# A change to a kernel

A Trainium2 kernel in Tile. Each change is traced through the code before it is run; then its result is given, and at the end why.

## The inputs

From the reference program:

~~~python
D_MODEL = 1024
BATCH = 1
SEQ = 512
DEPTH = 1
N_HEADS = 16
HEAD_DIM = 64
N_KV = 4
HPG = N_HEADS // N_KV
ATTN_DIM = N_HEADS * HEAD_DIM
KV_DIM = N_KV * HEAD_DIM
CMP_BLOCK = 32
CMP_STRIDE = 16
CMP_HIDDEN = 256
SEL_BLOCK = 64
N_SEL = 16
WINDOW = 512
Q_BLOCK = 128
FORCE_BONUS = 1e4
LRU_WIDTH = 1024
LRU_BLOCKS = 16
LRU_BW = LRU_WIDTH // LRU_BLOCKS
CONV_W = 4
LRU_C = 8.0
D_FF = -(-8 * D_MODEL // 768) * 256
IN_DIM = ATTN_DIM + 6 * KV_DIM + 3 * N_HEADS + 2 * LRU_WIDTH + 2 * D_MODEL
EPS = 1e-6
kernel_name = "hybrid_nsa_rglru_gated_block"
~~~

The reference program's inputs, by name, type and shape:

~~~text
x: float32 [1, 512, 1024]
norm1_g: float32 [1, 1024]
w_in: float32 [1, 1024, 6704]
q_norm_g: float32 [1, 64]
k_norm_g: float32 [1, 3, 64]
cmp_pos_k: float32 [1, 32, 64]
cmp_w1_k: float32 [1, 32, 64, 256]
cmp_b1_k: float32 [1, 256]
cmp_w2_k: float32 [1, 256, 64]
cmp_b2_k: float32 [1, 64]
cmp_pos_v: float32 [1, 32, 64]
cmp_w1_v: float32 [1, 32, 64, 256]
cmp_b1_v: float32 [1, 256]
cmp_w2_v: float32 [1, 256, 64]
cmp_b2_v: float32 [1, 64]
conv_w: float32 [1, 4, 1, 1024]
conv_b: float32 [1, 1024]
lru_wa: float32 [1, 16, 64, 64]
lru_ba: float32 [1, 1024]
lru_wi: float32 [1, 16, 64, 64]
lru_bi: float32 [1, 1024]
lru_lambda: float32 [1, 1024]
w_o_attn: float32 [1, 1024, 1024]
w_o_lru: float32 [1, 1024, 1024]
w_out: float32 [1, 1024, 1024]
norm2_g: float32 [1, 1024]
w_gate: float32 [1, 1024, 2816]
w_up: float32 [1, 1024, 2816]
w_down: float32 [1, 2816, 1024]
~~~

## The kernel

This version passes the check below. Parts that the changes do not touch are left out, as marked.

~~~python
import math
from contextlib import ExitStack
import concourse.bass as bass
import concourse.tile as tile
from concourse import mybir
from concourse._compat import with_exitstack
from concourse.masks import make_identity
F32 = mybir.dt.float32
F32R = mybir.dt.float32r
I32 = mybir.dt.int32
AF = mybir.ActivationFunctionType
OP = mybir.AluOpType
AX = mybir.AxisListType
PSUM = bass.MemoryType.PSUM
DRAM = bass.MemoryType.DRAM
P = 128
T = 512
D = 1024
NT = T // P
KT = D // P
NH = 16
NKV = 4
HD = 64
FF = 2816
FT = FF // P
NCMP = 31
BIG = 1e32
TAIL = 16.0
FILL_RATE = 2.55
EPS = 1e-6
C_LRUX = 2608
C_LRUG = 3632
C_MERGE = 4656
V_N1, V_N2, V_CW, V_CB, V_BA, V_BI, V_LAM, V_QG, V_KG, V_PK, V_PV = (
    0, 8, 16, 48, 56, 64, 72, 80, 81, 84, 100)
NVEC = 116
def cm(name, c0):
    return ("cols", name, ((c0, c0 + P),), 0, KT)
def cols(name, ranges, k0, nk):
    return ("cols", name, ranges, k0, nk)
K_COLS = ((1536, 1792), (2048, 2304))
V_COLS = ((1792, 2048),)
VG_COLS = ((2304, 2608),)
N_EARLY = 6
def w1_after(c):
    return [c] if c < 4 else [2 * c - 4, 2 * c - 3]
def weight_chunks():
    L = []
# ... lines 49 to 71 left out
def chunk_cols(key):
    if key[0] == "cols":
        return key[4] * sum(b - a for a, b in key[2])
    return 256 if key[0] == "w2" else 1024
@with_exitstack
def hybrid_block_kernel(ctx: ExitStack, tc: tile.TileContext, x: bass.AP, wpk: bass.AP,
                        vecs: bass.AP, rows: bass.AP, out: bass.AP):
    nc = tc.nc
    act, dve, pool, pe = nc.scalar, nc.vector, nc.gpsimd, nc.tensor
    ctx.enter_context(tc.manual_schedule())
    def open_pool(**kw):
        es = ExitStack()
        return es.enter_context(tc.tile_pool(reuse_waits="tile", **kw)), es
    def f(ap):
        return ap.bitcast(F32)
    const, _ = open_pool(name="const", bufs=1)
    ctx.enter_context(_)
    dram = ctx.enter_context(tc.tile_pool(name="spill", bufs=1, space=DRAM))
    hpool, _ = open_pool(name="hpool", bufs=16)
    ctx.enter_context(_)
    keys = weight_chunks()
# ... lines 93 to 96 left out
    class Weights:
        def __init__(self):
            self.loaded, self.cut_, self.used, self.stop = 0, 0, 0, len(keys)
            self.raw, self.parts = {}, {}
        def stage(self, pools, raws, los):
            self.pools, self.raws, self.los = pools, raws, los
        def load(self, upto):
            while self.loaded <= min(upto, len(keys) - 1):
                i = self.loaded
                n = chunk_cols(keys[i])
                raw = self.raws[i % len(self.raws)].tile([P, 1024], F32, tag="raw", name="raw", bufs=2)
                nc.sync.dma_start(raw[:, :n], bass.AP(tensor=wpk.tensor, offset=wpk.offset + offs[i],
                                                      ap=[[n, P], [1, n]]))
                self.raw[i] = raw[:, :n]
                self.loaded += 1
        def cut_steps(self, upto, on_hi=None, on_lo=None, n_steps=1):
            while self.cut_ <= min(upto, self.stop - 1):
# ... lines 114 to 117 left out
                if keys[i][0] == "w2":
                    hi, lo = [self.pools[1].tile([P, n], F32R, tag=m, name=m, bufs=1) for m in ("w2h", "w2l")]
                else:
                    hi = pool_.tile([P, 1024], F32R, tag="hi", name="whi")[:, :n]
                    lo = pool_.tile([P, 1024], F32R, tag="lo", name="wlo")[:, :n]
# ... lines 123 to 132 left out
        def cut(self, upto, **kw):
            for _ in self.cut_steps(upto, **kw):
                pass
        def get(self, key, k, ahead=1):
            i = self.used
            assert keys[i] == key, (keys[i], key)
            self.used += 1
            self.cut(i + ahead)
            self.load(i + ahead + 2)
            hi, lo = self.parts.pop(i)
            return [w.rearrange("p (k c) -> p k c", k=k) for w in (hi, lo)]
    W = Weights()
    def split(hi, lo, src):
        act.copy(hi, src)
        dve.tensor_tensor(out=lo, in0=src, in1=f(hi), op=OP.subtract)
    def split_scaled(hi, lo, src, g):
        act.activation(hi, src, AF.Copy, scale=g)
        dve.scalar_tensor_tensor(lo, src, g, f(hi), op0=OP.mult, op1=OP.subtract)
    def mm3(acc, a, b, start, stop):
        ah, al = a
        bh, bl = b
        pe.matmul(acc, lhsT=ah, rhs=bh, start=start, stop=False)
        pe.matmul(acc, lhsT=ah, rhs=bl, start=False, stop=False)
        pe.matmul(acc, lhsT=al, rhs=bh, start=False, stop=stop)
    def rsqrt_col(y, ss, scale, pool_, v0=None, w0=-0.5 * EPS):
        w = pool_.tile([P, 1], F32, tag="rcw", name="rcw")
        a = pool_.tile([P, 1], F32, tag="rca", name="rca")
        act.activation(a, ss, AF.Sqrt, bias=eps if v0 is None else v0, scale=scale)
        dve.tensor_scalar(w, ss, -0.5 * scale, w0, op0=OP.mult, op1=OP.add)
        dve.reciprocal(y, a)
        dve.tensor_scalar(a, y, y, w, op0=OP.mult, op1=OP.mult)
        dve.tensor_scalar(y, a, 1.5, y, op0=OP.add, op1=OP.mult)
    def rsqrt(y, ss, scale, n, pool_):
        v = pool_.tile([P, n], F32, tag="rsv", name="rsv")
        a = pool_.tile([P, n], F32, tag="rsa", name="rsa")
        act.activation(a, ss, AF.Sqrt, bias=eps, scale=scale)
        dve.tensor_scalar(v, ss, scale, EPS, op0=OP.mult, op1=OP.add)
        dve.reciprocal(y, a)
        dve.scalar_tensor_tensor(a, y, -0.5, y, op0=OP.mult, op1=OP.mult)
        dve.tensor_tensor(out=a, in0=a, in1=v, op=OP.mult)
        dve.scalar_tensor_tensor(y, a, 1.5, y, op0=OP.add, op1=OP.mult)
    def square_sum(src, dump, pool_):
        ss = pool_.tile([P, 1], F32, tag="nss", name="nss")
        act.activation(dump, src, AF.Square, accum_out=ss)
        return ss
    ps, ps_es = open_pool(name="ps", bufs=1, space=PSUM)
    PS = {"dense": 4, "s": 2, "t": 2}
    def bank(tag):
        return ps.tile([P, 512], F32, tag=tag, name="ps_" + tag, bufs=PS[tag])
    lru, lru_es = open_pool(name="lru", bufs=1)
    stage2, _ = open_pool(name="stage2", bufs=2, side="right")
    ctx.enter_context(_)
    stage, stage_es = open_pool(name="stage", bufs=3, side="right")
    five = (stage2, stage, stage, stage2, stage)
    W.stage(five, (stage2,), (dve,))
    xa, xa_es = open_pool(name="xa", bufs=2, side="right")
    xs = [xa.tile([P, D], F32, tag="x", name="xt", bufs=4) for _ in range(NT)]
    vec = const.tile([P, NVEC], F32, name="vec")
    def load_x(*ts):
        for t in ts:
            nc.sync.dma_start(xs[t], x[t * P:(t + 1) * P, :])
# ... lines 194 to 200 left out
    ident = const.tile([P, P], F32, name="ident")
    make_identity(nc, ident)
    tail = const.tile([P, 1], F32, name="tail")
    pool.memset(tail, -TAIL)
    eps = const.tile([P, 1], F32, name="eps")
    pool.memset(eps, EPS)
    warm = const.tile([P, 1], F32, name="warm")
    act.activation(warm, eps, AF.Sqrt)
    qg = const.tile([P, 1], F32, name="qg")
    c8 = const.tile([P, 8], F32, name="c8")
    c4 = const.tile([P, 8], F32, name="c4")
    hT = [(hpool.tile([P, T], F32R, tag="h", name="hth"), hpool.tile([P, T], F32R, tag="h", name="htl"))
          for _ in range(KT)]
    xn = lru.tile([P, NT, D], F32, tag="m", name="xn")
    def norm1_rows(t):
        y = xa.tile([P, 1], F32, tag="nsy", name="nsy")
        rsqrt_col(y, square_sum(xs[t], xn[:, t, :], xa), 1.0 / D, xa)
        dve.tensor_scalar(xn[:, t, :], xs[t], y, None, op0=OP.mult)
    def norm1_t(h):
        sl = slice(2 * h * P, 2 * h * P + 2 * P)
        for k in range(KT):
            pt = bank("t" if k % 2 else "s")[:, :2 * P]
            for j in range(2):
                pe.transpose(pt[:, j * P:(j + 1) * P], xn[:, 2 * h + j, k * P:(k + 1) * P], ident)
            split_scaled(hT[k][0][:, sl], hT[k][1][:, sl], pt, vec[:, V_N1 + k:V_N1 + k + 1])
    def mm_cm(acc, w, acts, sl=slice(0, T), between=None):
        wh, wl = w
        for k in range(KT):
            if between and k == KT // 2:
                between()
            mm3(acc[:, sl], (wh[:, k, :], wl[:, k, :]), [m[:, sl] for m in acts[k]], k == 0, k == KT - 1)
    def proj_cm(key, acts=None, tag="dense", **kw):
        w = W.get(key, KT, **kw)
        acc = bank(tag)
        mm_cm(acc, w, acts or hT)
        return acc
    lru_d = dram.tile([8, P, T], F32, name="lru_d")
    mg_d = dram.tile([16, P, T], F32, name="mg_d")
    gg = lru.tile([P, 8, T], F32, tag="gg", name="gg")
    av = lru.tile([P, 8, T], F32, tag="a", name="av")
    mv = lru.tile([P, 8, T], F32, tag="m", name="mv")
    tv = lru.tile([P, 8, T], F32, tag="ti", name="tv")
    def lt(dtype=F32, n=T):
        return lru.tile([P, 516], dtype, tag="lt", name="lt", bufs=9)[:, :n]
    def lru_consts():
        dve.tensor_scalar(qg, vec[:, V_QG:V_QG + 1], HD ** -0.5, None, op0=OP.mult)
        lam = vec[:, V_LAM:V_LAM + 8]
        e, s, s2, pz = [const.tile([P, 8], F32, name=f"lam{i}") for i in range(4)]
# ... lines 249 to 265 left out
    dm = const.tile([P, 512], F32, name="dm")
    cd = const.tile([P, NT, 32], F32, name="cd")
    valid = const.tile([P, NT], F32, name="valid")
    live = {}
    def lru_conv(c, acc):
        xb, xc = lt(n=T + 3), lt()
        pool.memset(xb[:, 0:3], 0.0)
        act.copy(xb[:, 3:T + 3], acc)
        cw = [vec[:, V_CW + 8 * j + c:V_CW + 8 * j + c + 1] for j in range(4)]
        dve.tensor_scalar(xc, xb[:, 0:T], cw[0], vec[:, V_CB + c:V_CB + c + 1], op0=OP.mult, op1=OP.add)
        for j in range(1, 4):
            dve.scalar_tensor_tensor(xc, xb[:, j:j + T], cw[j], xc, op0=OP.mult, op1=OP.add)
        live[c] = xc
    def lru_parts(c):
        xch, xcl = lt(F32R), lt(F32R)
        split(xch, xcl, live[c])
        live[c] = (live[c], xch, xcl)
    def lru_gates(c):
        xc, xch, xcl = live[c]
        pr, pi = bank("s"), bank("s")
        mm3(pr, (wa[0][:, c, :], wa[1][:, c, :]), (xch, xcl), True, True)
        mm3(pi, (wi[0][:, c, :], wi[1][:, c, :]), (xch, xcl), True, True)
        live[c] = (xc, pr, pi)
    def lru_coeffs(c):
# ... lines 290 to 295 left out
        act.activation(i, pi, AF.Sigmoid, bias=vec[:, V_BI + c:V_BI + c + 1])
        pool.tensor_scalar(nd, t_, 0.25, -0.25, op0=OP.mult, op1=OP.add)
        pool.tensor_scalar(e1, e1, math.exp(TAIL), 1.0, op0=OP.mult, op1=OP.add)
        dve.tensor_tensor(out=tv[:, c, :], in0=i, in1=xc, op=OP.mult)
        dve.tensor_tensor(out=nd, in0=e1, in1=nd, op=OP.mult)
# ... lines 301 to 303 left out
    def lru_scan(c):
        pool.tensor_tensor(out=tv[:, c, :], in0=tv[:, c, :], in1=mv[:, c, :], op=OP.mult)
        hs = live[c] = lt()
        dve.tensor_tensor_scan(hs, av[:, c, :], tv[:, c, :], 0.0, op0=OP.mult, op1=OP.add)
    def lru_out(c):
        lr = lt()
        pool.tensor_tensor(out=lr, in0=live.pop(c), in1=gg[:, c, :], op=OP.mult)
        nc.sync.dma_start(lru_d[c], lr)
    lo_half, hi_half = slice(0, 2 * P), slice(2 * P, T)
    acc3 = [bank("dense") for _ in range(3)]
    norm1_rows(0)
    norm1_rows(1)
    W.cut(0, on_lo=pool)
    norm1_t(0)
    first = [W.get(cm("w_in", C_LRUG), KT, ahead=0)]
# ... lines 319 to 323 left out
    consts = lru_consts()
    next(consts)
    first.append(W.get(cm("w_in", C_LRUG + P), KT, ahead=0))
    for a, w in zip(acc3, first):
# ... lines 328 to 341 left out
    for c in range(2, 8):
# ... lines 343 to 349 left out
        if c == 3:
            pool.iota(dm, pattern=[[-1, 512]], base=384, channel_multiplier=1,
                      allow_small_or_imprecise_dtypes=True)
            pool.iota(cd, pattern=[[P, NT], [-16, 32]], base=-31, channel_multiplier=1,
                      allow_small_or_imprecise_dtypes=True)
            pool.tensor_scalar(valid, cd[:, :, 0], 0.0, None, op0=OP.is_ge)
            for d in (dm, cd.rearrange("p t n -> p (t n)")):
                far = lt(n=d.shape[1])
                pool.tensor_scalar(far, d, 0.0, BIG, op0=OP.is_lt, op1=OP.mult)
                pool.tensor_tensor(out=d, in0=d, in1=far, op=OP.add)
    xa_es.close()
    bc, bc_es = open_pool(name="bc", bufs=2, side="right")
    bc2, bc2_es = open_pool(name="bc2", bufs=2, side="right")
    kvp = bc2.tile([P, 2, NKV, 256], F32, name="kvp", bufs=1)
    rowt = bc.tile([P, 640], F32, name="rowt", bufs=1)
    nc.sync.dma_start(rowt, rows[:, :640])
    def kv_evac(j, acc, copy):
        for gg2 in range(2):
            for par in range(2):
                o_ = kvp[par * 64:par * 64 + 64, j // 2, 2 * (j % 2) + gg2, :]
                i_ = acc[gg2 * 64:gg2 * 64 + 64, :].rearrange("p (u e) -> p u e", e=2)[:, :, par]
                copy(o_, i_)
# ... lines 372 to 382 left out
    def merge_gate(c, pool_, acc, **kw):
        mt = pool_.tile([P, T], F32, tag="mt", name="mt", **kw)
        act.activation(mt, acc, AF.Tanh, scale=0.5)
        nc.sync.dma_start(mg_d[c], mt)
    shifted = bc2.tile([P, 8, NKV, 32], F32, name="shifted", bufs=1)
    pool.memset(shifted[:, :, :, NCMP:], 0.0)
    blk = {}
    def blocks_add(kv, v):
        pos = vec[:, (V_PK, V_PV)[kv] + 8 * v:(V_PK, V_PV)[kv] + 8 * v + 8]
        pool.tensor_tensor(out=shifted[:, :, :, :NCMP],
                           in0=kvp[:, kv].rearrange("p g (n j) -> p j g n", j=8)[:, :, :, v:v + NCMP],
                           in1=pos[:, :, None, None].to_broadcast([P, 8, NKV, NCMP]), op=OP.add)
    def blocks_split(kv, v):
        blk[kv, v] = hi, lo = [bc2.tile([P, 8, P], F32R, tag="blk" + m, name="blk" + m) for m in "hl"]
        split(hi, lo, shifted.rearrange("p j g n -> p j (g n)"))
    def hidden_gelu(kv, hid):
        hx = hxt[:, 256 * kv:256 * kv + 256]
        hu = bc.tile([P, 256], F32, tag="hu", name="hu", bufs=1)
        dve.tensor_tensor(out=hx, in0=hid, in1=rowt[:, 256 * kv:256 * kv + 256], op=OP.add)
        dve.tensor_tensor(out=hu, in0=hx, in1=hx, op=OP.mult)
        dve.tensor_scalar(hu, hu, 0.044715, 1.0, op0=OP.mult, op1=OP.add)
        dve.tensor_tensor(out=hu, in0=hu, in1=hx, op=OP.mult)
        act.activation(hu, hu, AF.Tanh, scale=0.7978845608028654)
        dve.scalar_tensor_tensor(hx, hu, 1.0, hx, op0=OP.add, op1=OP.mult)
        return hx
    def hidden_t(hx):
        pt = bank("t")[:, :256]
        for j in range(2):
            pe.transpose(pt[:, j * P:(j + 1) * P], hx[:, j * P:(j + 1) * P], ident)
        hh = bc.tile([P, 256], F32R, tag="hh", name="hh", bufs=1)
        hl = bc.tile([P, 256], F32R, tag="hl", name="hl", bufs=1)
        split_scaled(hh, hl, pt, 0.5)
        return hh, hl
    def second_layer(kv, hp):
        pc = bank("t")[:, :HD]
        for j in range(2):
            mm3(pc, [m[:, j * P:(j + 1) * P] for m in hp], [m[:, 2 * kv + j, :] for m in w2], j == 0, j == 1)
        kc = bc.tile([P, HD], F32, tag="kc", name="kc")
        dve.tensor_tensor(out=kc, in0=pc, in1=rowt[:, 512 + HD * kv:512 + HD * (kv + 1)], op=OP.add)
        return kc
    def cmp_keys(kc):
        sq = bc.tile([P, HD], F32, tag="kcs", name="kcs", bufs=1)
        y = bc.tile([P, 1], F32, tag="nsy", name="nsy")
        rsqrt_col(y, square_sum(kc, sq, bc), 1.0 / HD, bc)
        kc2 = bc.tile([P, 256], F32, tag="hu", name="kc2", bufs=1)[:, :P]
        for r0 in (0, HD):
            dve.tensor_scalar(kc2[:, r0:r0 + HD], kc, y, None, op0=OP.mult)
        return kc2
    def cmp_keys_t(kc2):
        pt = bank("t")[:, :P]
        pe.transpose(pt, kc2, ident)
        spots = [m[:, 96:].rearrange("p (g n) -> p g n", n=P)[:, :, :32] for m in kpad]
        split_scaled(*spots, pt.rearrange("p (g n) -> p g n", n=32),
                     vec[:, V_KG:V_KG + 1])
    def cmp_values(kc):
        vc = bc.tile([P, P], F32R, tag="vc", name="vc", bufs=1)
        split(vc[:, :HD], vc[:, HD:], kc)
        return vc
    def cmp_values_place(vc):
        for h in range(NH):
            g_, i_ = divmod(h, 4)
            pool.tensor_copy(vcx[32 * i_:32 * i_ + 32, h, :], f(vc[32 * g_:32 * g_ + 32, :]))
    hid = [None, None]
    blocks_add(0, 0)
# ... lines 447 to 450 left out
    def lru_roots(*cs):
        for c in cs:
            act.activation(mv[:, c:c + 2, :], mv[:, c:c + 2, :], AF.Sqrt, scale=-4.0)
    lru_roots(0)
    acc = None
    for c in range(N_EARLY):
# ... lines 457 to 464 left out
        for n in w1_after(c):
# ... lines 466 to 469 left out
            for jj in range(4):
                mm3(hid[kv], [m[:, 4 * (n % 2) + jj, :] for m in blk[kv, cc // 2]],
                    [w[:, jj, :] for w in (wh, wl)], cc == 0 and jj == 0, cc == 3 and jj == 3)
        W.cut(W.used + 1)
        W.load(W.used + 3)
# ... lines 475 to 483 left out
            lru_out(2 * c - 3)
        if c < 4:
            lru_scan(2 * c)
            lru_scan(2 * c + 1)
        if c == 5:
            merge_gate(5, bc2, acc, bufs=1)
            hxt = bc.tile([P, 512], F32, tag="hx", name="hx", bufs=1)
            hxs = [hidden_gelu(kv, hid[kv]) for kv in range(2)]
            lru_es.close()
            vpool, v_es = open_pool(name="vpool", bufs=1)
            kpool, k_es = open_pool(name="kpool", bufs=8)
            vst = vpool.tile([P, 2, NT, NKV, P], F32R, name="vst")
            vcx = vpool.tile([P, NH, P], F32R, name="vcx")
            kpad = [vpool.tile([P, 96 + NKV * P], F32R, name=f"kpad{i}") for i in range(2)]
            gates = vpool.tile([P, NT, 48], F32, name="gates")
            gcmp = vpool.tile([P, NT, NH], F32, name="gcmp")
            for m in (vcx, *kpad):
                pool.memset(f(m), 0.0)
    bc2_es.close()
    qpool, q_es = open_pool(name="qpool", bufs=16)
    bt, bt_es = open_pool(name="bt", bufs=2, side="right")
    def tm_keys(ranges, step):
        return [cols("w_in", ranges, k, min(step, KT - k)) for k in range(0, KT, step)]
    def square_rows(src):
        ss = bt.tile([P, NT, 8], F32, tag="hss", name="hss")
        for t in range(NT):
            sq = bc.tile([P, 512], F32, tag="hx", name="sq", bufs=1)
            act.activation(sq, src[:, t, :], AF.Square)
            dve.tensor_reduce(ss[:, t, :], sq.rearrange("p (h d) -> p h d", d=HD), AX.X, OP.add)
        box["ss"] = ss
    def scale_rows(src):
        y = bt.tile([P, NT * 8], F32, tag="hsy", name="hsy")
        rsqrt(y, box["ss"].rearrange("p t h -> p (t h)"), 1.0 / HD, NT * 8, bt)
        for t in range(NT):
            v = src[:, t, :].rearrange("p (h d) -> p h d", d=HD)
            dve.tensor_tensor(out=v, in0=v, in1=y[:, 8 * t:8 * t + 8, None].to_broadcast([P, 8, HD]),
                              op=OP.mult)
    def pair_transpose(src, c):
        pt = bank("t")
        for t in range(NT):
            pe.transpose(pt[:, t * P:(t + 1) * P], src[:, t, c * P:(c + 1) * P], ident)
        return pt
    kst, qst = {}, {}
    def key_stacks(kn, c):
        br, gp2 = divmod(c, 2)
        gain = vec[:, V_KG + 1 + br:V_KG + 2 + br]
        pt = pair_transpose(kn, c)
        rows_ = [(slice(r0, r0 + HD), slice(HD - r0, P - r0)) for r0 in (0, HD)]
        stacks = []
        for i in range(2):
            g = 2 * gp2 + i
            if g not in kst:
                kst[g] = [kpool.tile([P, 2, T], F32R, tag="k", name="k" + m) for m in "hl"]
            stacks.append([m[:, br, :] for m in kst[g]])
        for (_, kl), (_, other) in zip(stacks, rows_):
            pool.memset(f(kl[other]), 0.0)
        for (kh, _), (r, _) in zip(stacks, rows_):
            act.activation(kh[r], pt[r], AF.Copy, scale=gain[r])
        for (kh, kl), (r, _) in zip(stacks, rows_):
            dve.scalar_tensor_tensor(kl[r], pt[r], gain[r], f(kh[r]), op0=OP.mult, op1=OP.subtract)
        for i, ((kh, kl), (r, other)) in enumerate(zip(stacks, rows_)):
            dve.tensor_copy(kh[other], f(kh[r]))
    def query_stacks(qn, c, h0):
        pt = pair_transpose(qn, c)
        todo = []
        for p0 in (0, HD):
            h = h0 + 2 * c + p0 // HD
            r0 = HD * (h // 4 % 2)
            src, r, other = slice(p0, p0 + HD), slice(r0, r0 + HD), slice(HD - r0, P - r0)
            q = qst[h] = qpool.tile([P, T], F32R, tag="q", name="q")
            act.activation(q[r], pt[src], AF.Copy, scale=qg[src])
            todo.append((q, src, r, other))
        for q, src, r, other in todo:
            dve.scalar_tensor_tensor(q[other], pt[src], qg[src], f(q[r]), op0=OP.mult, op1=OP.subtract)
    def value_stacks(br, t, acc):
        src = acc[:, :256].rearrange("p (g d) -> p g d", d=HD)
        split(vst[:, br, t, :, :HD], vst[:, br, t, :, HD:], src)
    cycle = ["dense"] * 4 + ["s"] * 2
    n_acc = 0
    def proj_tm(ranges, step, n, between):
        nonlocal n_acc
        accs = []
        for _ in range(NT):
            accs.append(bank(cycle[n_acc % 6])[:, :n])
            n_acc += 1
        k = 0
        for c, key in enumerate(tm_keys(ranges, step)):
            w = W.get(key, key[4], ahead=2)
            for t, acc in enumerate(accs):
                for kk in range(key[4]):
                    mm3(acc, [m[:, t * P:(t + 1) * P] for m in hT[k + kk]], [m[:, kk, :] for m in w],
                        k + kk == 0, k + kk == KT - 1)
            k += key[4]
            between(c)
        return accs
    W.stage(five, (stage2,), (pool, dve))
    W.stop = keys.index(cm("w_in", C_MERGE + P * N_EARLY))
    kn, qn0 = [bt.tile([P, NT, 512], F32, tag="big", name="kqn") for _ in range(2)]
    box = {}
    def between_k(c):
        if c == 1:
            box["h"] = hidden_t(hxs[0])
        elif c == 2:
            box["k"] = cmp_keys(second_layer(0, box["h"]))
            box["h"] = hidden_t(hxs[1])
        elif c == 3:
            cmp_keys_t(box["k"])
            box["v"] = cmp_values(second_layer(1, box["h"]))
    def between_q(src, stacks):
        def between(c):
            (square_rows, scale_rows, lambda _: stacks(0, 2), lambda _: None)[c](src)
        return between
    def keys_in(*cs):
        for c in cs:
            key_stacks(kn, c)
    def queries_in(*cs):
        for c in cs:
            query_stacks(qn0, c, 0)
    def hold(dst, accs):
        for t, acc in enumerate(accs):
            act.copy(dst[:, t, :], acc)
    hold(kn, proj_tm(K_COLS, 2, 512, between_k))
    hold(qn0, proj_tm(((0, 512),), 2, 512, between_q(kn, keys_in)))
    keys_in(1, 3)
    qn1 = bt.tile([P, NT, 512], F32, tag="big", name="kqn")
    hold(qn1, proj_tm(((512, 1024),), 2, 512, between_q(qn0, queries_in)))
    queries_in(1, 3)
    square_rows(qn1)
    W.stage(five, (stage2,), (dve,))
    def between_vg(c):
        if c == 0:
            scale_rows(qn1)
        if c == 2:
            assert W.cut_ == W.used, (W.cut_, W.used)
            W.stop = len(keys)
            W.stage((stage2,), (stage2,), (dve,))
            W.cut(W.used)
            W.load(W.used + 2)
        for k in ((), (0, 1), ())[c]:
            query_stacks(qn1, k, 8)
    accs = proj_tm(V_COLS, 4, 256, lambda c: cmp_values_place(box["v"]) if c == 0 else None)
    for t, acc in enumerate(accs):
        value_stacks(0, t, acc)
    accs = proj_tm(VG_COLS, 3, 304, between_vg)
    for t, acc in enumerate(accs):
        act.activation(gates[:, t, :], acc[:, 256:304], AF.Tanh, scale=0.5)
        value_stacks(1, t, acc)
    for k in (2, 3):
        query_stacks(qn1, k, 8)
    dve.tensor_scalar(gates, gates, 0.5, 0.5, op0=OP.mult, op1=OP.add)
    dve.tensor_tensor(out=gcmp, in0=gates[:, :, 0:48:3], in1=valid[:, :, None].to_broadcast([P, NT, NH]),
                      op=OP.mult)
    bt_es.close()
    bc_es.close()
    stage_es.close()
    ps_es.close()
    at, at_es = open_pool(name="attn", bufs=2, side="right")
    ps, ps_es = open_pool(name="ps_attn", bufs=1, space=PSUM)
    PS.clear()
    PS.update(dense=2, s=2, t=2, pv=2)
    slopes = [2.0 ** (-8.0 * (h + 1) / NH) for h in range(NH)]
    aT, pcx, bias, accs, probs, stat, pvs, pts = {}, {}, {}, {}, {}, {}, {}, {}
    cstate = {}
    def head_bias(h):
        bias[h] = at.tile([P, 512], F32, tag="bias", name="bias")
        pool.tensor_scalar(bias[h], dm, -slopes[h], 1.0, op0=OP.mult, op1=OP.mult)
    def cmp_scores(g):
        acc = bank("s")
        for i in range(4):
            for j in range(2):
                pe.matmul(acc, lhsT=kpad[j][:, P * g + 96 - 32 * i:P * g + 224 - 32 * i], rhs=qst[4 * g + i],
                          start=i == 0 and j == 0, stop=i == 3 and j == 1)
        cstate[g] = acc
    def cmp_scores_copy(g):
        acc = cstate[g]
        sT = at.tile([P, T], F32, tag="sT", name="sT", bufs=1)
        act.copy(sT, acc)
        cstate[g] = sT
    def cmp_scores_t(g):
        sT = cstate[g]
        pt = bank("t")
        for t in range(NT):
            pe.transpose(pt[:, t * P:(t + 1) * P], sT[:, t * P:(t + 1) * P], ident)
        cstate[g] = pt
    def cmp_bias(g):
        pt = cstate[g].rearrange("p (t i n) -> p t i n", i=4, n=32)
        sc = at.tile([P, 16, 32], F32, tag="sT", name="sc", bufs=1)
        st = at.tile([P, 3, 16], F32, tag="cst", name="cst")
        sq = sc.rearrange("p (t i) n -> p t i n", i=4)
        for i in range(4):
            dve.scalar_tensor_tensor(sq[:, :, i, :], cd, -slopes[4 * g + i], pt[:, :, i, :],
                                     op0=OP.mult, op1=OP.add)
        cstate[g] = (sc, st)
    def cmp_max(g):
        sc, st = cstate[g]
        dve.tensor_reduce(st[:, 0, :], sc, AX.X, OP.max)
    def cmp_sub(g):
        sc, st = cstate[g]
        pool.tensor_tensor(out=sc, in0=sc, in1=st[:, 0, :, None].to_broadcast([P, 16, 32]), op=OP.subtract)
    def cmp_exp(g):
        sc, _ = cstate[g]
        act.activation(sc, sc, AF.Exp)
    def cmp_sum(g):
        sc, st = cstate[g]
        dve.tensor_reduce(st[:, 1, :], sc, AX.X, OP.add)
    def cmp_gate(g):
        sc, st = cstate[g]
        dve.tensor_scalar(st[:, 1, :], st[:, 1, :], 1e-30, None, op0=OP.max)
        dve.reciprocal(st[:, 1, :], st[:, 1, :])
        dve.tensor_tensor(out=st[:, 2, :].rearrange("p (t i) -> p t i", i=4),
                          in0=st[:, 1, :].rearrange("p (t i) -> p t i", i=4),
                          in1=gcmp[:, :, 4 * g:4 * g + 4], op=OP.mult)
    def cmp_scale(g):
        sc, st = cstate[g]
        pool.tensor_tensor(out=sc, in0=sc, in1=st[:, 2, :, None].to_broadcast([P, 16, 32]), op=OP.mult)
    def cmp_probs_t(g):
        sc, _ = cstate.pop(g)
        pt = bank("t")
        for t in range(NT):
            pe.transpose(pt[:, t * P:(t + 1) * P],
                         sc[:, 4 * t:4 * t + 4, :].rearrange("p i n -> p (i n)"), ident)
        cstate[g] = pt
    def cmp_probs_hi(g):
        pt = cstate[g]
        pch = at.tile([P, T], F32R, tag="pch", name="pch", bufs=2)
        act.copy(pch, pt)
        cstate[g] = (pt, pch)
    def cmp_probs_lo(g):
        pt, pch = cstate.pop(g)
        pcl = at.tile([P, T], F32R, tag="pcl", name="pcl", bufs=2)
        dve.tensor_tensor(out=pcl, in0=pt, in1=f(pch), op=OP.subtract)
        pcx[g] = (pch, pcl)
    def scores(h, br, t):
        n = P * (t + 1)
        both = 2 * n <= 512
        if both and br:
            return
        acc = bank("s")
        lq = qst[h][:, t * P:(t + 1) * P]
        out = acc[:, :2 * n].rearrange("p (b n) -> p b n", b=2) if both else acc[:, :n]
        for j, m in enumerate(kst[h // 4]):
            pe.matmul(out, lhsT=lq, rhs=m[:, :, :n] if both else m[:, br, :n], start=j == 0, stop=j == 1)
        for b in range(2) if both else (br,):
            accs[h, b, t] = out[:, b, :] if both else out
    def row_max(h, br, t):
        if br == 0 and t == NT - 1:
            stat[h] = at.tile([P, 2, 2, NT], F32, tag="st", name="st", bufs=3)
        p = probs[h, br, t] = at.tile([P, P * (t + 1)], F32, tag=f"p{t}", name=f"p{t}", bufs=4 if t else 3)
        dve.tensor_tensor_reduce(out=p, in0=accs.pop((h, br, t)), in1=bias[h][:, 384 - t * P:512], scale=-1.0,
                                 scalar=3e38, op0=OP.add, op1=OP.min, accum_out=stat[h][:, 0, br, t:t + 1])
    def exponent(h, br, t):
        p = probs[h, br, t]
        act.activation(p, p, AF.Exp, bias=stat[h][:, 0, br, t:t + 1], scale=-1.0,
                       accum_out=stat[h][:, 1, br, t:t + 1])
    def normalize(h):
        sm = stat[h][:, 1].rearrange("p b t -> p (b t)")
        dve.tensor_scalar(sm, sm, 1e-30, None, op0=OP.max)
        dve.reciprocal(sm, sm)
        for br in range(2):
            c = 3 * h + 1 + br
            for t in range(NT):
                p = probs[h, br, t]
                pool.tensor_scalar(p, p, stat[h][:, 1, br, t:t + 1], gates[:, t, c:c + 1], op0=OP.mult, op1=OP.mult)
    GROUPS = [[(0, 0)], [(0, 1), (0, 3)], [(1, 0)], [(1, 1), (1, 3)], [(0, 2), (1, 2)]]
    def probs_t(h, gi):
        pt = bank("t")
        o_ = 0
        for br, k in GROUPS[gi]:
            for t in range(k, NT):
                pe.transpose(pt[:, o_:o_ + P], probs[h, br, t][:, k * P:(k + 1) * P], ident)
                o_ += P
        pts[h, gi] = [pt]
    def probs_hi(h, gi):
        ph = at.tile([P, T], F32R, tag="pth", name="pth", bufs=3)
        act.copy(ph, pts[h, gi][0])
        pts[h, gi].append(ph)
    def probs_lo(h, gi):
        pt, ph = pts[h, gi]
        pl = at.tile([P, T], F32R, tag="ptl", name="ptl", bufs=3)
        dve.tensor_tensor(out=pl, in0=pt, in1=f(ph), op=OP.subtract)
        pts[h, gi] = (ph, pl)
    def values_cmp(h):
        pvs[h] = bank("pv")
        pch, pcl = pcx[h // 4]
        pe.matmul(pvs[h], lhsT=vcx[:, h, :], rhs=pch, start=True, stop=False)
        pe.matmul(pvs[h], lhsT=vcx[:, h, :], rhs=pcl, start=False, stop=False)
    def values(h, gi):
        ph, pl = pts.pop((h, gi))
        o_ = 0
        for si, (br, k) in enumerate(GROUPS[gi]):
            w = T - k * P
            lv = vst[:, br, k, h // 4, :]
            pe.matmul(pvs[h][:, k * P:], lhsT=lv, rhs=ph[:, o_:o_ + w], start=False, stop=False)
            pe.matmul(pvs[h][:, k * P:], lhsT=lv, rhs=pl[:, o_:o_ + w], start=False,
                      stop=gi == 4 and si == 1)
            o_ += w
    def combine_a(h):
        if h % 2 == 0:
            cstate["o"] = at.tile([P, T], F32, tag="ot", name="ot", bufs=1)
        r = slice(HD * (h % 2), HD * (h % 2) + HD)
        act.copy(cstate["o"][r], pvs[h][HD:])
    def combine_b(h):
        ot = cstate["o"]
        r = slice(HD * (h % 2), HD * (h % 2) + HD)
        dve.tensor_tensor(out=ot[r], in0=pvs.pop(h)[:HD], in1=ot[r], op=OP.add)
        if h % 2:
            ah = qpool.tile([P, T], F32R, tag="q", name="ah")
            al = qpool.tile([P, T], F32R, tag="q", name="al")
            pool.tensor_copy(ah, ot)
            pool.tensor_tensor(out=al, in0=ot, in1=f(ah), op=OP.subtract)
            aT[h // 2] = (ah, al)
    ml = []
    def gate_tile(c, **kw):
        mt = at.tile([P, T], F32, name="mt", **kw)
        nc.sync.dma_start(mt, mg_d[c])
        return mt
    lT = []
    lraw = {}
    later = []
    box["lru"] = 0
    def do_later():
        while later:
            later.pop(0)()
        if len(lT) < box["lru"] and len(lT) in lraw:
            lru_split(len(lT))
    def lru_load(k):
        lraw[k] = at.tile([P, T], F32, tag="lr", name="lraw")
        nc.sync.dma_start(lraw[k], lru_d[k])
    def lru_split(k):
        if k < 3:
            both = kpool.tile([P, 2, T], F32R, tag="k", name="lhl")
            hi, lo = both[:, 0, :], both[:, 1, :]
        else:
            hi, lo = [hpool.tile([P, T], F32R, tag="h", name="l" + m) for m in "hl"]
        raw = lraw.pop(k)
        act.copy(hi, raw)
        lT.append((hi, lo))
        def rest():
            dve.tensor_tensor(out=lo, in0=raw, in1=f(hi), op=OP.subtract)
            if k + 2 < KT:
                lru_load(k + 2)
        later.append(rest)
    def fill_tile(key, acts, on_k=None):
        w = W.get(key, KT, ahead=0)
        box["cuts"] = W.cut_steps(W.used, n_steps=4)
        acc = bank("dense")
        for k in range(KT):
            if on_k:
                on_k(k)
            while len(acts) <= k:
                yield
            for _ in mm3_steps(acc, (w[0][:, k, :], w[1][:, k, :]), acts[k], k == 0, k == KT - 1):
                yield
        for _ in box["cuts"]:
            pass
        return acc
    def filler():
        for c in range(N_EARLY, 16):
            def on_k(k):
                if c == 15 and k in (2, 3):
                    lru_load(k - 2)
                elif c == 15 and k == 4:
                    box["lru"] = 3
            acc = yield from fill_tile(cm("w_in", C_MERGE + P * c), hT, on_k)
            later.append(lambda c=c, acc=acc: merge_gate(c, at, acc, bufs=1))
        box["lru"] = KT
        for c in range(8):
            def on_k(k):
                if k == 6:
                    box["m"] = gate_tile(8 + c, tag="mt", bufs=1)
            acc = yield from fill_tile(cm("w_o_lru", P * c), lT, on_k)
            if c == 6:
                box["u"] = kpool.tile([P, 2, T], F32, tag="k", name="u2")
            u = hpool.tile([P, T], F32, tag="h", name="u") if c < 6 else box["u"][:, c - 6, :]
            later.append(lambda u=u, m=box["m"], acc=acc: dve.scalar_tensor_tensor(u, m, 1.0, acc, op0=OP.add, op1=OP.mult))
            ml.append(u)
    def mm3_steps(acc, a, b, start, stop):
        for i, (l, r) in enumerate(((0, 0), (0, 1), (1, 0))):
            pe.matmul(acc, lhsT=a[l], rhs=b[r], start=start and i == 0, stop=stop and i == 2)
            yield
    fill = filler()
    owed = 0.0
    box["cuts"] = iter(())
    def fill_up(n):
        nonlocal owed
        owed += n
        while owed >= 1:
            owed -= 1
            next(fill, None)
    CMP_AT = {1: cmp_scores, 2: cmp_scores_copy, 3: cmp_scores_t, 4: cmp_bias, 5: cmp_max, 6: cmp_sub,
              8: cmp_exp, 9: cmp_sum, 10: cmp_gate, 11: cmp_scale, 15: cmp_probs_t, 16: cmp_probs_hi,
              17: cmp_probs_lo}
    order = [(h, br, t) for h in range(NH) for t in reversed(range(NT)) for br in range(2)]
    head_bias(0)
    fill_up(14)
    for step in CMP_AT.values():
        step(0)
        do_later()
        fill_up(5)
    scores(*order[0])
    lag = None
    pend = []
    for n in range(8 * NH + 10):
        H, j = divmod(n, 8)
        h = H - 1
        if n + 1 < len(order):
            scores(*order[n + 1])
        if H < NH:
            row_max(*order[n])
        if j == 0 and 0 < H <= NH:
            normalize(H - 1)
        if lag is not None:
            probs_lo(*lag)
            lag = None
        if j == 3 and H > 1:
            combine_b(H - 2)
        new = j - 3 if 0 <= h < NH and j >= 3 else None
        if new is not None:
            probs_t(h, new)
            lag = (h, new)
        g, cj = divmod(n - 16, 32)
        if 0 <= g < 3 and cj in CMP_AT:
            CMP_AT[cj](g + 1)
        if H < NH:
            exponent(*order[n])
            if j == 3 and H + 1 < NH:
                head_bias(H + 1)
        if new is not None:
            probs_hi(*lag)
        next(box["cuts"], None)
        if j == 2 and H > 1:
            combine_a(H - 2)
        do_later()
        fill_up(FILL_RATE)
        if new is not None:
            pend.append((n + 2, h, new))
        while pend and pend[0][0] <= n:
            _, h_, g_ = pend.pop(0)
            if g_ == 0:
                values_cmp(h_)
            values(h_, g_)
    combine_a(NH - 1)
    combine_b(NH - 1)
    for _ in fill:
        do_later()
    do_later()
    mT = []
    for c in range(8):
        mt = gate_tile(c, tag="lr")
        acc = proj_cm(cm("w_o_attn", P * c), [aT[k] for k in range(8)], tag="s", ahead=1)
        dve.scalar_tensor_tensor(mt, mt, 1.0, acc, op0=OP.add, op1=OP.mult)
        dve.tensor_tensor(out=mt, in0=mt, in1=ml[c], op=OP.add)
        hi = hpool.tile([P, T], F32R, tag="h", name="mh")
        lo = hpool.tile([P, T], F32R, tag="h", name="ml")
        split_scaled(hi, lo, mt, 0.5)
        mT.append((hi, lo))
    at_es.close()
    q_es.close()
    k_es.close()
    v_es.close()
    ps_es.close()
    def late_pool(**kw):
        p_, es = open_pool(**kw)
        ctx.enter_context(es)
        return p_
    stage3 = late_pool(name="stage3", bufs=3, side="right")
    x2p = late_pool(name="x2p", bufs=1)
    h2p = late_pool(name="h2p", bufs=1)
    gp = late_pool(name="gp", bufs=28)
    fp = late_pool(name="fp", bufs=2, side="right")
    ps = late_pool(name="ps_ffn", bufs=8, space=PSUM)
    PS.clear()
    PS.update(b=8)
    W.stage((stage2, stage3, stage3, stage2, stage3), (stage2, stage3), (dve,))
    x2 = x2p.tile([P, NT, D], F32, name="x2")
    for t in range(NT):
        nc.sync.dma_start(x2[:, t, :], x[t * P:(t + 1) * P, :])
    def wkey(name, h, c):
        return cols(name, ((512 * h, 512 * h + 512),), 2 * c, 2)
    h2q = [[h2p.tile([P, 4, T], F32R, name=f"h2{m}{b}") for m in "hl"] for b in range(2)]
    h2T = [[m[:, k % 4, :] for m in h2q[k // 4]] for k in range(KT)]
    xn2, sums = {}, {}
    halves = (slice(0, 512), slice(512, D))
    gain2 = [gp.tile([P, 512], F32, tag="g", name="gain2") for _ in halves]
    for sl, g in zip(halves, gain2):
        nc.sync.dma_start(g, rows[:, 640 + sl.start:640 + sl.stop])
    def norm2_sums(t):
        xn2[t] = [gp.tile([P, 512], F32, tag="g", name="xn2") for _ in halves]
        ss, v0, w0 = [fp.tile([P, 2], F32, tag="n" + m, name="n" + m, bufs=2) for m in "svw"]
        for h, sl in enumerate(halves):
            dve.tensor_tensor(out=x2[:, t, sl], in0=x2[:, t, sl], in1=acc[t][h], op=OP.add)
            act.activation(fp.tile([P, T], F32, tag="sg", name="sq"), x2[:, t, sl], AF.Square,
                           accum_out=ss[:, h:h + 1])
            pool.tensor_tensor(out=xn2[t][h], in0=x2[:, t, sl], in1=gain2[h], op=OP.mult)
        dve.tensor_scalar(v0[:, :1], ss[:, :1], 1.0 / D, EPS, op0=OP.mult, op1=OP.add)
        dve.tensor_scalar(w0[:, :1], v0[:, :1], -0.5, None, op0=OP.mult)
        sums[t] = (ss[:, 1:], v0[:, :1], w0[:, :1])
    def norm2_scale(t):
        ss, v0, w0 = sums[t]
        y = fp.tile([P, 1], F32, tag="nsy", name="nsy")
        rsqrt_col(y, ss, 1.0 / D, fp, v0, w0)
        act.activation(xn2[t][0], xn2[t][0], AF.Copy, scale=y)
        dve.tensor_scalar(xn2[t][1], xn2[t][1], y, None, op0=OP.mult)
    def norm2_t(t):
        for b in range(2):
            pt = bank("b")
            for kk in range(4):
                pe.transpose(pt[:, kk * P:(kk + 1) * P], xn2[t][b][:, kk * P:(kk + 1) * P], ident)
            split(*[m[:, :, t * P:(t + 1) * P] for m in h2q[b]], pt.rearrange("p (k n) -> p k n", n=P))
    acc = [[bank("b") for _ in range(2)] for _ in range(NT)]
    def out_mm(t, k, w):
        for h in range(2):
            mm3(acc[t][h], [m[:, t * P:(t + 1) * P] for m in mT[k]],
                [m[:, 0, 512 * h:512 * h + 512] for m in w], k == 0, k == KT - 1)
    late = 3
    for k in range(KT - late):
        w = W.get(cols("w_out", ((0, D),), k, 1), 1, ahead=2)
        for t in range(NT):
            out_mm(t, k, w)
    ws = [W.get(cols("w_out", ((0, D),), k, 1), 1, ahead=late - 1 - i) for i, k in enumerate(range(KT - late, KT))]
    W.cut(W.used + 1)
    for t in range(NT):
        for k in range(late):
            if t == 3 and k == late - 1:
                norm2_t(1)
            out_mm(t, KT - late + k, ws[k])
        if t == 3:
            W.cut(W.used + 2, on_lo=pool)
        if t:
            norm2_scale(t - 1)
        norm2_sums(t)
        if t == 2:
            norm2_t(0)
    norm2_scale(3)
    gT = []
    units = [(n, i) for i in range(FT) for n in ("w_gate", "w_up")]
    early = 3
    w, acc = [], []
    for n, i in units[:early]:
        w.append(W.get(cm(n, P * i), KT, ahead=0))
        acc.append(bank("b"))
        mm_cm(acc[-1], w[-1], h2T, lo_half, between=(lambda: norm2_t(len(w))) if len(w) > 1 else None)
    gate_acc = None
    for n, (name, i) in enumerate(units):
        if n < early:
            a = acc[n]
            mm_cm(a, w[n], h2T, hi_half)
            W.cut(W.used)
        else:
            a = bank("b")
            mm_cm(a, W.get(cm(name, P * i), KT, ahead=2), h2T)
        if name == "w_gate":
            gate_acc = a
            continue
        sg = fp.tile([P, T], F32, tag="sg", name="sg")
        act.activation(sg, gate_acc, AF.Silu)
        dve.tensor_tensor(out=sg, in0=sg, in1=a, op=OP.mult)
        pool_, tag = (gp, "g") if i < 14 else (hpool, "h")
        hi = pool_.tile([P, T], F32R, tag=tag, name="gh")
        lo = pool_.tile([P, T], F32R, tag=tag, name="gl")
        split(hi, lo, sg)
        gT.append((hi, lo))
    for h in range(2):
        tiles = [(t, 0, 512) for t in range(NT)]
        if h:
            tiles[-1:] = [(NT - 1, 0, 256), (NT - 1, 256, 512)]
        acc = [bank("b") for _ in tiles]
        for c in range(FT // 2):
            wh, wl = W.get(wkey("w_down", h, c), 2, ahead=2)
            last = c == FT // 2 - 1
            order = [(kk, i) for i in range(len(tiles)) for kk in range(2)] if last else \
                    [(kk, i) for kk in range(2) for i in range(len(tiles))]
            for kk, i in order:
                k = 2 * c + kk
                t, n0, n1 = tiles[i]
                mm3(acc[i][:, :n1 - n0], [m[:, t * P:(t + 1) * P] for m in gT[k]],
                    (wh[:, kk, n0:n1], wl[:, kk, n0:n1]), k == 0, k == FT - 1)
        for (t, n0, n1), a in zip(tiles, acc):
            if n0 == 0:
                o_ = fp.tile([P, 512], F32, tag="o", name="o", bufs=3)
            n = 512 * h
            dve.tensor_tensor(out=o_[:, n0:n1], in0=x2[:, t, n + n0:n + n1], in1=a[:, :n1 - n0], op=OP.add)
            nc.sync.dma_start(out[t * P:(t + 1) * P, n + n0:n + n1], o_[:, n0:n1])
def _pack(inputs):
# ... lines 1068 to 1071 left out
    for key in weight_chunks():
        if key[0] == "cols":
# ... lines 1074 to 1076 left out
            parts.append(m.reshape(nk, P, -1).transpose(1, 0, 2))
        elif key[0] == "diag":
            m = np.zeros((P, 8, P), np.float32)
            for b in range(16):
                r = HD * (b % 2)
                m[r:r + HD, b // 2, r:r + HD] = w[key[1]][b]
            parts.append(m)
        elif key[0] == "w1":
            m = w[key[1]].reshape(16, P, 256)[4 * key[2]:4 * key[2] + 4]
            parts.append(m.transpose(1, 0, 2))
        else:
            m = np.stack([w["cmp_w2_" + s].reshape(2, P, HD) for s in "kv"])
            parts.append(m.transpose(2, 0, 1, 3))
    wpk = np.concatenate([np.ascontiguousarray(p).reshape(-1) for p in parts])
    def col(v):
        return v.reshape(-1, P).T
# ... lines 1093 to 1104 left out
def kernel(**inputs):
# ... lines 1106 to 1110 left out
    for name, a in _pack(inputs).items():
        arrays[f"in_{name}_dram"] = a
        args.append(nc.dram_tensor(f"in_{name}_dram", a.shape, mybir.dt.from_np(a.dtype),
                                   kind="ExternalInput").ap())
    args.append(nc.dram_tensor("out_0_dram", (T, D), F32, kind="ExternalOutput").ap())
# ... lines 1116 to 1120 left out
~~~

## The check

Each version is built for the chip and then run in the instruction-level simulator with its race detector on. The run must end, and the outputs must be finite and agree with the reference within bounds. A version can fail by a data race, a semaphore race, a deadlock, NaN or inf, wrong values, a read of memory that it has not written, or a refusal by the build. The simulator fills memory that was never written with NaN and refuses most reads of bytes that still belong to an earlier tile. Tile gives a tile its slot at its first write; tiles of one tag take their slots in the order in which the code first writes them, while other ready work may be reordered; a deadlock over slots is found when the kernel is built. The race detector takes semaphore waits and drains, with what follows from them, as order. Queue order serves between TensorE's matmuls and transposes, except in the row-tile case below; on another engine it does not order a compute instruction's write after an earlier compute instruction's read, whatever the distance. It also counts as data races, when nothing orders them, two engines on one PSUM bank and 32-partition quadrant, reads included; two matmuls from different row tiles of one tiling mode into one bank and quadrant; and two Pool instructions in which different Q7 cores both read or both write the same 16 partitions, the cores being counted from each operand's start partition. A wait on an engine's compute instruction covers its earlier compute instructions. Most reads of SBUF or PSUM bytes last written under another tensor's name are refused, padding included.

## Change 1, to the kernel above

~~~diff
--- before.py
+++ after.py
@@ -616,7 +616,7 @@
         if c == 2:
             assert W.cut_ == W.used, (W.cut_, W.used)
             W.stop = len(keys)
-            W.stage((stage2,), (stage2,), (dve,))
+            W.stage((stage2,), (stage2,), (pool,))
             W.cut(W.used)
             W.load(W.used + 2)
         for k in ((), (0, 1), ())[c]:
@@ -840,10 +840,12 @@
     def filler():
         for c in range(N_EARLY, 16):
             def on_k(k):
-                if c == 15 and k in (2, 3):
-                    lru_load(k - 2)
-                elif c == 15 and k == 4:
+                if c == 14 and k in (0, 1):
+                    lru_load(k)
+                elif c == 14 and k == 3:
                     box["lru"] = 3
+                elif c == 15 and k > 1:
+                    box["lru"] = 2 + k
             acc = yield from fill_tile(cm("w_in", C_MERGE + P * c), hT, on_k)
             later.append(lambda c=c, acc=acc: merge_gate(c, at, acc, bufs=1))
         box["lru"] = KT
@@ -911,6 +913,8 @@
         if new is not None:
             probs_hi(*lag)
         next(box["cuts"], None)
+        if j % 2:
+            next(box["cuts"], None)
         if j == 2 and H > 1:
             combine_a(H - 2)
         do_later()
@@ -927,6 +931,7 @@
     for _ in fill:
         do_later()
     do_later()
+    W.stage((stage2,), (stage2,), (dve,))
     mT = []
     for c in range(8):
         mt = gate_tile(c, tag="lr")
~~~

### Trace

1. The hunks in order.
 - Hunk 1: in `between_vg`, the last `W.stage` before attention gives `los` as `(pool,)` instead of `(dve,)`. It concerns the stage2 tags "hi", "lo" and "raw".
 - Hunk 2: in `filler`, `lru_load(0)` and `lru_load(1)` move from c == 15 (k = 2, 3) to c == 14 (k = 0, 1). `box["lru"] = 3` moves from c = 15, k = 4 to c = 14, k = 3. For c == 15 and k > 1, `box["lru"] = 2 + k`. It touches tag "lr" (2 slots), kpool tag "k" (8 slots) and hpool tag "h" (16 slots).
 - Hunk 3: a second `next(box["cuts"], None)` on odd j.
 - Hunk 4: `W.stage((stage2,), (stage2,), (dve,))` before the w_o_attn loop.

2. Hunk 1. Is a low-part subtraction legal on Pool? Its use of `los` lies in `cut_steps`, which is partly left out. The printed code already passes `(pool, dve)` to `W.stage`, and `W.cut(0, on_lo=pool)` also puts such work on Pool. The operands are raw, hi and lo tiles, all from SBUF pools, so the Trainium skill's rule that GpSimd cannot touch PSUM is not met here. The cross-engine waits are generated. This closes as far as the printed lines reach.

3. Hunk 3. `box["cuts"] = W.cut_steps(W.used, n_steps=4)` is an iterator, and `next(..., None)` on an exhausted one does nothing. `fill_tile` drains it with `for _ in box["cuts"]: pass` before the next tile's `W.get`. A faster drain does not change which chunk is cut. Closed by that loop.

4. Hunk 4. The pools and raws equal the previous stage call's, so `i % len(self.raws)` stays 0 and only the low-part engine changes. Closed.

5. Hunk 2, the hpool side. At c = 15 and k = 2 the limit becomes 4, allowing `lru_split(3)`, which takes two "h" slots. The 16 slots hold hT, first written in k order, so split 3 replaces hT[0]. The last reads of hT[0] are the k = 0 matmuls of c = 15. `on_k(2)` runs only after those were issued. At general k the limit 2 + k allows splits up to 1 + k, which replace hT[k - 2], also already read in c = 15. At k = 7 the limit is 9, but `len(lT) in lraw` stops at 8, since `rest` loads only `k + 2 < KT`. This closes.

6. The raw loads. `lru_load(0)` and `lru_load(1)` fill the two "lr" slots. `rest` of split k loads k + 2 after the two reads of raw k. lru_d was stored by `lru_out` well before. This closes.

7. The kpool side. For k < 3 `lru_split` takes a tag "k" tile from kpool, which has 8 slots. `kst[g] = [kpool.tile(...) for m in "hl"]` for g = 0..3 fills all 8. Question: how many are free when splits 0, 1 and 2 are now written? A group's pair is freed by its last `scores`: group 0 by head 3, group 1 by head 7.

8. Timing of the generator. Each tile makes 24 yields (8 k, three matmuls). Before the main loop there are `fill_up(14)` and 13 entries of `CMP_AT` at 5 each, 79 calls in all. After iteration n the total is floor(79 + 2.55(n + 1)). hT is complete, so `while len(acts) <= k` adds none for c < 16.

9. Old timing, to calibrate. c = 15 begins after 216 calls; k = 4 is reached at call 229. 79 + 2.55(n + 1) ≥ 229 gives n = 58. `do_later` stands before `fill_up`, so split 0 comes at n = 59, split 1 at n = 60, split 2 at n = 61.
 Head 7 occupies order 56..63. For t = 1 and t = 0 `both` holds, so br = 1 returns at once and order[62] is the last score that reads kst[1]. It is issued at the top of n = 61, ahead of that iteration's `do_later`. Splits 0 and 1 can use the two slots of kst[0]; split 2 needs one of kst[1], and its last reader is just issued. If slots instead follow first-write order, split 1 at n = 60 waits only for the score of n = 61, and nothing that PE needs before that score lies behind it on ACT.

10. New timing. c = 14 begins after 192 calls; k = 0 is call 193, reached at n = 44; k = 3 is call 202, and 79 + 2.55(n + 1) ≥ 202 gives n = 48. Split 0 comes at n = 49, split 1 at n = 50, split 2 at n = 51. At n = 51 the scores issued are order[52], head 6. kst[1] is still to be read by the rest of head 6 and by head 7, up to n = 61.

11. What does split 2 wait for? Its first write is `act.copy(hi, raw)` on ACT. Only two of the eight slots, those of kst[0], can be free, and splits 0 and 1 hold them; the last reads of the lT tiles are in w_o_lru, which follows. So in the best case split 2 waits for a score matmul of n = 61. With slots in first-write order, kst[1]'s low tile comes second (the two `pool.memset(f(kl[other]), 0.0)` run before any kh write), and split 1 already waits at n = 50.

12. Can PE reach n = 61 while ACT stands at that copy? The schedule is set by `tc.manual_schedule()`, and the Trainium skill gives ScalarE a strict FIFO queue. Behind the copy on ACT are `exponent` for n ≥ 52 and `probs_hi` for n ≥ 52. On PE, `probs_t(5, 1)` at n = 52 and `probs_t(5, 2)` at n = 53 may take the two "t" banks. `probs_t(5, 3)` at n = 54 needs the bank of n = 52, which is released only after `probs_hi(5, 1)` and `probs_lo(5, 1)`. `probs_hi(5, 1)` stands behind the blocked copy. Also `values(5, 1)`, issued at n = 54, reads the tile that it writes. PE therefore stops near n = 54, before the scores of n = 61.

13. The cycle is: ACT copy of split 2 → release of kst[1] → PE score of order[62] → PE `probs_t` of n = 54 → ACT `probs_hi` of n = 52 → the ACT copy ahead of it. One doubt remains: whether the builder would let the later ACT work overtake the slot-blocked copy, and later DVE work the subtraction of `rest` that reads it, so that the copy could slide to n = 61, ahead of its first matmul near call 247. The use of a manual schedule makes that unlikely, and the old trigger lands on the very iteration in which kst[1] is released.

14. Weighing. Hunks 1, 3 and 4 close on the printed lines, and the hpool half of hunk 2 follows hT's reads correctly. The kpool half moves splits about ten iterations ahead of the release of kst[1], and the ring of waits closes between ACT and PE. No value would be read early, since slot reuse waits for the old tile's readers. The forecast is a deadlock over the "k" slots, found when the kernel is built.

Verdict before the run: it deadlocks (chance of passing: 13 in 100).

### Result

The version deadlocked.

~~~text
DeadlockException: Deadlock detected!
Tile lhl_3899 (needed by I-3900, InstTensorCopy from kernel.py::819) is waiting for a slot of tag 'k' of pool 'kpool' (bufs=8); all of that tag's slots are held by kh_2105, kh_2167, kh_2169, kl_2106, kl_2168, kl_2170, lhl_3848, lhl_3870.
Tile lraw_3922 (needed by I-3923, InstDMACopy from kernel.py::811) is waiting for a slot of tag 'lr' of pool 'attn' (bufs=2); all of that tag's slots are held by lraw_3868, lraw_3897.
Tile ps_t_3954 (needed by I-3955, InstMatmult from kernel.py::753) is waiting for a slot of tag 't' of pool 'ps_attn' (bufs=2); all of that tag's slots are held by ps_t_3907, ps_t_3934.
If the tiles on a line above must be live at the same time, raise bufs= for their tag or give some of them another tag.
  line 1121, in kernel: with _tile.TileContext(nc) as tc:
~~~

## Trying a fix

Step 11 found it: `lhl_3899` is split 2's tile, waiting on tag 'k' while `lhl_3848` and `lhl_3870` hold kst[0]'s old slots and six `kh`/`kl` tiles remain; `ps_t_3954` is step 12's third `probs_t`. Split 2 needs an early slot: hT[0]'s in hpool; split 7 takes its kpool place.

~~~diff
--- before.py
+++ after.py
@@ -811,5 +811,5 @@
         nc.sync.dma_start(lraw[k], lru_d[k])
     def lru_split(k):
-        if k < 3:
+        if k in (0, 1, 7):
             both = kpool.tile([P, 2, T], F32R, tag="k", name="lhl")
             hi, lo = both[:, 0, :], both[:, 1, :]
@@ -844,5 +844,5 @@
                     lru_load(k)
                 elif c == 14 and k == 3:
-                    box["lru"] = 3
+                    box["lru"] = 2
                 elif c == 15 and k > 1:
                     box["lru"] = 2 + k
~~~

Splits 0 and 1 keep kst[0]'s slots at n = 49 and 50. Splits 2 to 6 follow from n = 57 into hT[0] to hT[4], each already read in c = 15. Split 7 comes no sooner than n = 62, after the score of order[62] frees kst[1]. Totals stay three lhl tiles in kpool and ten in hpool, so u and u2 still fit. The remaining risk is a fault hidden behind the first, perhaps in the Pool cuts. Chance of passing: 85 in 100.

The patched version passed the check.

The run confirms, in the simulator only and not on a chip, that the kernel builds and its outputs pass; it tests none of the hunks alone, and the iteration numbers remain counts. The patch cures the fault: split 2 no longer competes for kst[1]'s slots, and no ordering is added. It gives up part of the change: split 2 moves from n = 51 to n = 57, still before the old n = 61.

## Why change 1 failed

Tile releases a slot only after its tile's last readers, so a first write that takes the slot must not stand, on an in-order engine, ahead of work those readers need. That ACT and PE keep the written order is inferred from `manual_schedule` and fits the deadlock. Before the change, `box["lru"] = 3` at c == 15, k == 4 put split 2 at n = 61, just behind the score that frees the slot.

On a chip. The build stops while the instructions are being ordered, so no program exists and nothing reaches a chip.

The trace in hindsight. Steps 10 to 12 decided it: the counts of 79 calls, n = 48, n = 51 and the stop of PE at n = 54 fit the message.

Step 11 offers one wrong alternative: "split 1 already waits at n = 50". The message lists two `lhl` tiles among the holders, so split 1 had its slot and split 2 was the one waiting.

Step 13 left open whether later ACT work could overtake the blocked copy; the deadlock fits that it did not. Step 2 rested on the partly left-out `cut_steps`. The failing build stopped too early to test it, but the patched version keeps hunks 1, 3 and 4 unchanged and passed, which agrees with steps 2 to 4 without proving each hunk alone.

To carry over. When a change advances the point at which a new tile is taken from a shared tag, count the slots whose last uses come earlier in the schedule. If they are too few, check whether the first write would stall, on an in-order engine, ahead of work that the last uses of a slot still held need, directly or through other engines.
